# A change to a kernel

A Trainium2 kernel in raw Bass. Each change is traced through the code before it is run; then its result is given, and at the end why.

## The inputs

From the reference program:

~~~python
D_MODEL = 1024
BATCH = 1
SEQ = 512
DEPTH = 2
A_HEADS = 4
A_NOPE = 64
A_ROPE = 32
A_V = 64
Q_LORA = 192
KV_LORA = 128
ROPE_THETA = 10000.0
B_HEADS = 4
B_DIM = 64
DILATED_PATTERNS = ((128, 1), (512, 4), (2048, 16))
DIL_BLOCK = 128
C_HEADS = 4
C_DIM = 64
IDX_HEADS = 8
IDX_DIM = 32
IDX_TOPK_MAX = 256
D_HEADS = 4
D_QK = 32
D_V = 64
BRANCH_WIDTH = 256
MIX_WIDTH = 4 * BRANCH_WIDTH
NUM_BUCKETS = 32
MAX_DISTANCE = 2048
BIAS_HEADS = B_HEADS + C_HEADS + D_HEADS
Q_BLOCK = 128
NEG_INF = -1e30
EPS = 1e-6
SPLIT_SIZES = (
    Q_LORA, KV_LORA, A_ROPE, BRANCH_WIDTH,
    BRANCH_WIDTH, BRANCH_WIDTH, BRANCH_WIDTH, BRANCH_WIDTH,
    BRANCH_WIDTH, BRANCH_WIDTH, BRANCH_WIDTH, IDX_HEADS * IDX_DIM, IDX_DIM, IDX_HEADS, BRANCH_WIDTH,
    2 * D_HEADS * D_QK, 2 * D_HEADS * D_QK, D_HEADS * D_V, BRANCH_WIDTH,
)
IN_COLS = sum(SPLIT_SIZES)
kernel_name = "hybrid_mla_dilated_dsa_diff_parallel_heads"
_drawn_inputs = setup_inputs
def setup_inputs(seed: int = 0) -> dict:
    key = jax.random.key(seed)
    ks = jax.random.split(key, 12)
    nrm = jax.random.normal
    return {
        "x": nrm(ks[0], (BATCH, SEQ, D_MODEL), jnp.float32),
        "w_in": nrm(ks[1], (DEPTH, D_MODEL, IN_COLS), jnp.float32) * D_MODEL ** -0.5,
        "w_out": nrm(ks[2], (DEPTH, MIX_WIDTH, D_MODEL), jnp.float32) * MIX_WIDTH ** -0.5,
        "norm_pre": 1.0 + 0.05 * nrm(ks[3], (DEPTH, D_MODEL), jnp.float32),
        "norm_post": 1.0 + 0.05 * nrm(ks[4], (DEPTH, D_MODEL), jnp.float32),
        "mla_q_norm": 1.0 + 0.05 * nrm(ks[5], (DEPTH, Q_LORA), jnp.float32),
        "mla_kv_norm": 1.0 + 0.05 * nrm(ks[6], (DEPTH, KV_LORA), jnp.float32),
        "mla_w_uq": nrm(ks[7], (DEPTH, Q_LORA, A_HEADS * (A_NOPE + A_ROPE)), jnp.float32) * Q_LORA ** -0.5,
        "mla_w_ukv": nrm(ks[8], (DEPTH, KV_LORA, A_HEADS * (A_NOPE + A_V)), jnp.float32) * KV_LORA ** -0.5,
        "diff_lambda": 0.1 * nrm(ks[9], (DEPTH, 4, D_QK), jnp.float32),
        "diff_subln": 1.0 + 0.05 * nrm(ks[10], (DEPTH, D_V), jnp.float32),
        "rel_bias": 0.5 * nrm(ks[11], (NUM_BUCKETS, BIAS_HEADS), jnp.float32),
    }
def setup_inputs(seed=0):
    import zlib
    import numpy as np
    out = dict(_drawn_inputs(seed))
    spreads = {}
    factors = {'mla_q_norm': 3.823}
    for name, (base, spread) in spreads.items():
        noise = np.random.default_rng([zlib.crc32(name.encode()), seed]).standard_normal(out[name].shape)
        drawn = base * np.exp(spread * noise) if base else spread * noise
        out[name] = jnp.asarray(drawn.astype(out[name].dtype))
    for name, factor in factors.items():
        out[name] = (out[name] * factor).astype(out[name].dtype)
    return out
~~~

## The kernel

This version passes the check below. Parts that the changes do not touch are left out, as marked.

~~~python
from contextlib import ExitStack
import numpy as np
import concourse.bass as bass
from concourse import mybir
F32 = mybir.dt.float32
F32R = mybir.dt.float32r
ALU = mybir.AluOpType
ACT = mybir.ActivationFunctionType
AX_X = mybir.AxisListType.X
P = 128
DEPTH, SEQ, DM = 2, 512, 1024
NB = SEQ // P
KC = DM // P
HD = 64
HEADS = 4
A_QK, A_ROPE, QL, KVL = 96, 32, 192, 128
# ... lines 17 to 20 left out
EPS = 1e-6
# ... lines 22 to 52 left out
GO_W = DM // NGO
# ... lines 54 to 57 left out
SEL_BLOCKS = (3, 2, 1)
N_CONSTS = 12
TOPK_ROUNDS = 3 * TOPK // 8
BRANCHES = "DBCA"
# ... lines 62 to 71 stand in the diff
TOFF = [sum(P * (NB - k) for k in range(kb)) for kb in range(NB)]
HEAD_UNITS = [("u", 0), ("u", 1), ("unit", "cv", 0), ("u", 2), ("unit", "cv", 1), ("u", 3), ("unit", "cv", 2),
              ("unit", "cv", 3)]
FIRST_START = [("hmean", 0), ("hnorm", 0), ("u", 0), ("hmean", 1), ("half", 0), ("hnorm", 1), ("hmean", 2), ("u", 1),
               ("unit", "cv", 0), ("hnorm", 2), ("hmean", 3), ("half", 1), ("u", 2), ("unit", "cv", 1), ("hnorm", 3),
               ("half", 2), ("u", 3), ("unit", "cv", 2), ("half", 3), ("unit", "cv", 3)]
NEXT_START = [
# ... lines 79 to 81 left out
    [("u", 1), 3, ("hmean", 3), ("half", 0), ("unit", "cv", 0), ("half", 1), ("u", 2), ("hnorm", 3), ("unit", "cv", 1),
     ("half", 2), ("u", 3), ("unit", "cv", 2), ("half", 3), ("unit", "cv", 3)]
]
SCHEDULE = """
# ... lines 86 to 105 stand in the diff
    rounds = 0
    for words in SCHEDULE.replace("\n", ",").split(","):
        words = words.split()
        if not words:
            continue
        step = tuple(int(w) if w.isdigit() else w for w in words)
# ... lines 112 to 122 left out
        for tb in range(NB):
# ... lines 124 to 127 left out
SEQUENCE = sequence()
def units_of(step):
    k = step[0]
    if k == "u":
        return ["dve", "dve"]
    if k == "unit":
# ... lines 134 to 140 stand in the diff
    if k == "aup_head":
        return ["dve"]
    if k == "aup":
# ... lines 144 to 153 left out
UNIT_AT, UNIT_READER, UNIT_HIGH, UNIT_TURNED = {}, [], [], []
for _s in STEPS:
    UNIT_AT[_s] = len(UNIT_READER)
# ... lines 157 to 159 left out
NU = len(UNIT_READER)
def emptied(n, who):
    full, rest = divmod(n + 1, NU)
    return full * UNIT_READER.count(who) + UNIT_READER[:rest].count(who)
# ... lines 164 to 170 stand in the diff
NS_IDX = IDXH * (NB - 1)
NSJ = NB * sum(MAPS)
S_AT = [NB * sum(MAPS[:j]) for j in range(NJ + 1)]
NS = NS_IDX + NSJ
# ... lines 175 to 197 left out
    at = {("u", 2): [1], ("unit", "cv", 3): [2], ("y01",): [NGI + 3], ("y", 0): [NG]}
# ... lines 199 to 209 left out
def trunk(nc, x, w_in, w_out, norm_pre, norm_post, mla_q_norm, mla_kv_norm, mla_w_uq, mla_w_ukv,
# ... lines 211 to 217 left out
    with ExitStack() as ctx:
# ... lines 219 to 225 left out
        def at(name, room_name, shape, dt, skip=0):
            return nc.alloc_sbuf_tensor_at(name, shape, dt, offset=arena[room_name] + skip)
        KB = 1024
# ... lines 229 to 255 left out
        mix = at("mix", "uT", [P, 2, KC, SEQ], F32R)
        gate = at("gate", "gate", [P, KC, SEQ], F32)
        probs = [at(f"probs{i}", f"probs{i}", [P, PACK], F32) for i in range(4)]
        turned = [at(f"turned{i}", f"turned{i}", [P, PACK], F32) for i in range(2)]
# ... lines 260 to 267 left out
        staging = at("staging", "staging", [P, 2, 2, SEQ], F32R)
        tokq = [at(f"tokq{i}", "staging", [P, HEADS, A_QK], F32, skip=1536 * i) for i in range(2)]
        tokk = [at(f"tokk{i}", "staging", [P, HEADS, A_QK], F32, skip=3072 + 1536 * i) for i in range(2)]
        ropet = at("ropet", "staging", [P, HEADS, A_ROPE], F32, skip=6144)
# ... lines 272 to 282 stand in the diff
        mask = at("mask", "mask", [P, SEQ], F32)
        latq = at("latq", "latent", [P, 2, SEQ], F32)
        wuq = at("wuq", "wuq", [P, 2, HEADS * A_QK], F32)
        wukv = at("wukv", "wukv", [P, HEADS * P], F32)
# ... lines 287 to 298 left out
        wide = [at(f"wide{i}", "wide", [P, NB, 2, HD], F32, skip=2 * KB * i) for i in range(2)]
        tiny_at = [arena["small"]]
        def tiny(name, shape):
            n = (4 * int(np.prod(shape[1:])) + 31) // 32 * 32
            t = nc.alloc_sbuf_tensor_at(name, shape, F32, offset=tiny_at[0])
            tiny_at[0] += n
            assert tiny_at[0] <= top[0]
            return t
        ident = tiny("ident", [P, P])
# ... lines 308 to 310 left out
        best = tiny("best", [P, 8])
        negmax = tiny("negmax", [P, 4, 2, NB])
        sums = tiny("sums", [P, 4, 2, NB])
        inv = tiny("inv", [P, 4, 2, NB])
# ... lines 315 to 321 stand in the diff
        asum = tiny("asum", [P, 2, NB])
        lamdot = tiny("lamdot", [P, DEPTH, 2])
        neglam = tiny("neglam", [P, DEPTH])
        subln = tiny("subln", [P, DEPTH])
        gq = tiny("gq", [P, DEPTH, 2])
        gkv = tiny("gkv", [P, DEPTH])
        bank = ctx.enter_context(nc.psum_tensor("bank", [P, 8, 512], F32))
        WORK, SCORE, TURN, PV = 0, 2, 5, 7
        gspread = bank[:, TURN:TURN + 2, :].rearrange("p b c -> p (b c)")
        def unit_bank(n):
            l, i = divmod(n, NU)
            if UNIT_TURNED[i]:
                return SCORE + i % 2
            if i == NU - 1:
                return WORK + 1
            return WORK + (l * (NU - sum(UNIT_TURNED)) + i - sum(UNIT_TURNED[:i])) % 2
        def sem(name):
            return ctx.enter_context(nc.semaphore(name))
# ... lines 340 to 347 left out
        gpre_loaded, gpost_loaded, a_loaded = sem("gpre_loaded"), sem("gpost_loaded"), sem("a_loaded")
        w_loaded = [sem(f"w_loaded{i}") for i in range(SLOTS)]
        w_high_done, w_low_done = sem("w_high_done"), sem("w_low_done")
        half_loaded, half_high, half_low = sem("half_loaded"), sem("half_high"), sem("half_low")
        grow_loaded, gspread_ready = sem("grow_loaded"), sem("gspread_ready")
        squares_summed, means_ready, roots_ready = sem("squares_summed"), sem("means_ready"), sem("roots_ready")
        u_ready = sem("u_ready")
        unit_ready, high_written = sem("unit_ready"), sem("high_written")
        emptied_by = {"act": sem("emptied_by_act"), "dve": sem("emptied_by_dve")}
        parts_stored = [sem(f"parts_stored{i}") for i in range(2)]
        stack_loaded = [sem(f"stack_loaded{i}") for i in range(len(STACKED))]
        scores_ready, relu_done, index_added = sem("scores_ready"), sem("relu_done"), sem("index_added")
        select_done, bias_ready = sem("select_done"), sem("bias_ready")
        shifted, exp_done, probs_ready = sem("shifted"), sem("exp_done"), sem("probs_ready")
        asum_stored, asum_loaded = sem("asum_stored"), sem("asum_loaded")
# ... lines 363 to 369 stand in the diff
        vector_step, lam_exp = sem("vector_step"), sem("lam_exp")
        out_stored = sem("out_stored")
        def wait_unit_emptied(eng, n):
            who = UNIT_READER[n % NU]
            eng.wait_ge(emptied_by[who], emptied(n, who))
        def wait_w_loaded(eng, g):
            eng.wait_ge(w_loaded[g % SLOTS], 16 * sum(len(GROUPS[i % NG][1]) if i % NG < NGI else 1
                                                      for i in range(g % SLOTS, g + 1, SLOTS)))
        def wait_w_used(eng, g):
            l, i = divmod(g, NG)
            if i < NGI:
                eng.wait_ge(unit_ready, l * NU + LAST_UNIT[i] + 1)
            else:
                eng.wait_ge(y_ready, y_count(l, i - NGI, NB - 1))
        def jobs_scored(l, j):
# ... lines 385 to 394 stand in the diff
        ctx.enter_context(nc.allow_non_contiguous_dma(reason="norm weights of a few hundred elements, turned"))
        block = ctx.enter_context(nc.Block())
        @block.sync
        def _(sp):
# ... lines 399 to 416 left out
            def spread(row, n):
# ... lines 418 to 453 left out
            for l, step in SEQUENCE:
# ... lines 455 to 480 left out
                if step[0] == "unit" and step[1:] in STACKED:
                    s = STACKED.index(step[1:])
                    wait_unit_emptied(sp, l * NU + UNIT_AT[step])
                    before = 6 * l + s - 2
# ... lines 485 to 539 left out
                        sp.dma_start(out[0, tb * P:(tb + 1) * P, :], hX[:, tb, :]).then_inc(out_stored, 16)
            sp.wait_ge(out_stored, 16 * NB)
            sp.wait_ge(h_stored, 16 * NB * (DEPTH - 1))
        @block.gpsimd
# ... lines 544 to 549 stand in the diff
                    return
                if g == 1:
                    pool.wait_ge(w_low_done, 1)
                w = WIDTH[g % NG]
                s = g % SLOTS
                for k in range(0, KC, LOW_KS):
# ... lines 556 to 558 left out
                    ins = nc.gpsimd.tensor_tensor(w_low[:, s, ks, 0:w], w_raw[:, s, ks, 0:w],
                                                  w_high[:, s, ks, 0:w].bitcast(F32), ALU.subtract)
                ins.then_inc(w_low_done, 1)
            def root(r):
                pool.wait_ge(means_ready, r + 1)
# ... lines 564 to 567 left out
            for l, step in SEQUENCE:
# ... lines 569 to 572 left out
                if step[0] == "fill":
# ... lines 574 to 579 left out
                    for q in range(1, NB):
                        ins = nc.gpsimd.tensor_tensor(buf[:, POFF[q]:POFF[q] + WID[q]],
# ... lines 582 to 585 left out
        def _(act):
# ... lines 587 to 622 left out
            for l, step in SEQUENCE:
# ... lines 624 to 628 left out
                if (l, step) in ((0, ("hnorm", 0)), (0, ("u", 0))):
                    half = int(kind == "u")
                    ks, w = slice(4 * half, 4 * half + 4), WIDTH[0]
                    act.wait_ge(w_loaded[0] if half else half_loaded, 16 * len(GROUPS[0][1]))
                    nc.scalar.activation(w_high[:, 0, ks, 0:w], w_raw[:, 0, ks, 0:w], ACT.Copy
                                         ).then_inc(w_high_done if half else half_high, 1)
# ... lines 635 to 638 left out
                if kind == "unit":
                    name, c = step[1:]
                    n = l * NU + UNIT_AT[step]
                    b = bank[:, unit_bank(n), :]
                    scale = {"qi": 1 / 16, "dq": DQK ** -0.5, "cqq": HD ** -0.5, "bq": HD ** -0.5}.get(name, 1.0)
                    if step[1:] in STACKED:
                        s = STACKED.index(step[1:])
# ... lines 646 to 652 stand in the diff
                        act.wait_ge(scores_ready, l * NS + NS_IDX + S_AT[4])
                    act.wait_ge(unit_ready, n + 1)
                    if name in ("cv", "dv", "bv"):
# ... lines 656 to 658 left out
                        nc.scalar.activation(v[:, c, :], b[:, 0:256], ACT.Copy).then_inc(emptied_by["act"], 1)
                    elif step[1:] == ("cq", 0):
                        nc.scalar.activation(latq[:, 0, :], b, ACT.Copy).then_inc(emptied_by["act"], 1)
                    elif step[1:] == ("cq", 1):
                        nc.scalar.activation(latq[0:96, 1, :], b[0:96, :], ACT.Copy)
                        nc.scalar.activation(kidx[64:96, :], b[96:128, :], ACT.Copy)
                        nc.scalar.activation(kidx[0:32, :], b[96:128, :], ACT.Copy).then_inc(high_written, 1)
                    elif name == "ckv":
                        nc.scalar.activation(latkv[:], b, ACT.Copy).then_inc(emptied_by["act"], 1)
# ... lines 668 to 689 left out
                if kind == "scores":
                    j = step[1]
                    for i in range(step[2], step[3]):
# ... lines 693 to 695 left out
                        nc.scalar.activation(pr, pr, ACT.Exp, bias=negmax[:, j % 4, m, q:q + 1], scale=-1.0,
                                             accum_out=sums[:, j % 4, m, q:q + 1]).then_inc(exp_done, 1)
                if kind == "turn":
                    j, kb = step[1:]
                    jj = l * NJ + j
                    if kb == 0 and jj >= 2:
                        ll, before = divmod(jj - 2, NJ)
                        act.wait_ge(pv_ready, ll * NPV + PV_OF[before] + 1)
                    if kb == 0 and j == 0 and l > 0:
                        act.wait_ge(u_ready, (l + 1) * NB)
                    t = jj * NB + kb
                    w = P * (NB - kb)
# ... lines 708 to 723 stand in the diff
                    wait_unit_emptied(act, l * NU + UNIT_AT[("unit", "ckv", 0)])
                    nc.scalar.activation(sq[:, 0, :], latq[:, 0, :], ACT.Square)
                    nc.scalar.activation(sq[0:64, 1, :], latq[0:64, 1, :], ACT.Square)
                    nc.scalar.activation(sq[:, 2, :], latkv[:], ACT.Square).then_inc(lat_squared, 1)
                if kind == "asums":
                    n = l * NU + UNIT_AT[step]
                    act.wait_ge(unit_ready, n + 1)
                    nc.scalar.activation(arow[:], bank[:, unit_bank(n), :], ACT.Copy).then_inc(emptied_by["act"], 1)
                if kind == "aup":
# ... lines 733 to 735 left out
                    if tb == 0:
                        act.wait_ge(roots_ready, r + 1)
# ... lines 738 to 772 left out
        def _(dve):
            steps = [0]
            def after(ins):
                steps[0] += 1
                ins.then_inc(vector_step, 1)
                dve.wait_ge(vector_step, steps[0])
# ... lines 779 to 786 left out
            def norm_h(l, tb):
# ... lines 788 to 795 left out
                if tb >= 2:
                    dve.wait_ge(unit_ready, l * NU + UNIT_AT[("u", tb - 2)] + 2)
# ... lines 798 to 800 left out
            def low_u(l, tb):
                for half in range(2):
                    n = l * NU + UNIT_AT[("u", tb)] + half
                    dve.wait_ge(high_written, highs(n))
                    ks, ts = slice(4 * half, 4 * half + 4), slice(tb * P, (tb + 1) * P)
                    nc.vector.tensor_tensor(uT[:, 1, ks, ts], bank[:, unit_bank(n), :].rearrange("p (k t) -> p k t", k=4),
                                            uT[:, 0, ks, ts].bitcast(F32), ALU.subtract).then_inc(emptied_by["dve"], 1)
            after(nc.vector.memset(means[:], 1.0))
            def lambda_dots():
                pair = lamin[:].rearrange("p l (e t) d -> p l e t d", t=2)
                after(nc.vector.tensor_tensor(lampr[:], pair[:, :, :, 0, :], pair[:, :, :, 1, :], ALU.mult))
                nc.vector.tensor_reduce(lamdot[:], lampr[:], AX_X, ALU.add).then_inc(lam_dots, 1)
            def lambdas():
# ... lines 814 to 824 left out
            def normalise(l, j):
                dve.wait_ge(exp_done, l * NSJ + S_AT[j + 1])
                bufs = probs_buffers(j)
                i = j % 4
                if MAPS[j] == 2:
# ... lines 830 to 835 stand in the diff
                                                             coef[:, i, q:q + 1], probs[bufs[0]][:, sl],
                                                             ALU.mult, ALU.add)
                    ins.then_inc(probs_ready, 1)
                else:
                    nc.vector.reciprocal(inv[:, i, 0], sums[:, i, 0]).then_inc(inv_ready, 1)
            for l, step in SEQUENCE:
# ... lines 842 to 848 left out
                if (l, step) in ((0, ("hnorm", 0)), (0, ("u", 0))):
                    half = int(kind == "u")
# ... lines 851 to 864 left out
                if kind == "unit" and UNIT_READER[UNIT_AT[step]] == "dve":
# ... lines 866 to 870 left out
                    if name == "cq":
                        ins = nc.vector.tensor_tensor(kidx[32:64, :], b[96:128, :], kidx[0:32, :].bitcast(F32),
                                                      ALU.subtract)
                    elif name[0] == "g":
                        k = 2 * "abcd".index(name[1]) + c
                        ins = nc.vector.scalar_tensor_tensor(gate[:, k, :], gate[:, k, :], 1.0, b, ALU.add, ALU.mult)
                    else:
# ... lines 878 to 883 left out
                        ins = nc.vector.scalar_tensor_tensor(lo, b, scale, hi.bitcast(F32), ALU.mult, ALU.subtract)
                    ins.then_inc(emptied_by["dve"], 1)
                if kind == "idx":
                    h = step[1]
                    for q in SEL_BLOCKS:
# ... lines 889 to 892 left out
                        before = mask[:, SEQ - WID[q]:SEQ] if h == 0 else row
# ... lines 894 to 907 left out
                if kind == "scores":
                    j = step[1]
                    br, h = JOBS[j]
# ... lines 911 to 914 left out
                    elif last_user(j) is not None:
                        dve.wait_ge(turn_ready, NB * (l * NJ + last_user(j) + 1))
# ... lines 917 to 926 left out
                if kind == "norm":
                    normalise(l, step[1])
                if kind == "spread":
# ... lines 930 to 973 stand in the diff
                    dve.wait_ge(a_loaded, 48 * (l + 1))
                    nc.vector.tensor_scalar(wuq[:, 0, :], wuq[:, 0, :], gq[:, l, 0:1], A_QK ** -0.5, ALU.mult, ALU.mult)
                    nc.vector.tensor_scalar(wuq[0:QL - P, 1, :], wuq[0:QL - P, 1, :], gq[0:QL - P, l, 1:2],
                                            A_QK ** -0.5, ALU.mult, ALU.mult)
                    nc.vector.tensor_scalar(wukv[:], wukv[:], gkv[:, l:l + 1], None, ALU.mult).then_inc(a_folded, 1)
                    dve.wait_ge(asum_loaded, 32 * (l + 1))
                    after(nc.vector.tensor_scalar(means[:, r % 2, 0:4], asum[:, 0, :], 1.0 / QL, EPS, ALU.mult, ALU.add))
                    nc.vector.tensor_scalar(means[:, r % 2, 4:8], asum[:, 1, :], 1.0 / KVL, EPS, ALU.mult, ALU.add
                                            ).then_inc(means_ready, 1)
                    dve.wait_ge(unit_ready, n + 1)
# ... lines 984 to 991 left out
                if kind == "aup":
# ... lines 993 to 1009 left out
                    nc.vector.tensor_tensor(rot, rot, ropet[:], ALU.add).then_inc(tokq_ready, 1)
                if kind == "mix":
                    k = step[1]
                    dve.wait_ge(mix_high, l * KC + MIX_ORDER.index(k) + 1)
                    nc.vector.tensor_tensor(mix[:, 1, k, :], gate[:, k, :], mix[:, 0, k, :].bitcast(F32),
                                            ALU.subtract).then_inc(mix_low, 1)
                if kind == "y":
                    tb = step[1]
# ... lines 1018 to 1025 stand in the diff
                    r = ROOT_AT[l, ("y", tb)]
                    if tb == 0:
                        dve.wait_ge(gpost_loaded, 16 * (l + 1))
                    nc.vector.tensor_tensor(yg[:, tb, :], bank[:, 2 * tb:2 * tb + 2, :].rearrange("p b c -> p (b c)"),
                                            gpost[:], ALU.mult).then_inc(y_emptied, 1)
                    dve.wait_ge(roots_ready, r + 1)
                    dve.wait_ge(y_emptied, l * NB + tb + 1)
                    dve.wait_ge(h_loaded[tb], 16 * (l + 2))
                    nc.vector.scalar_tensor_tensor(hX[:, tb, :], yg[:, tb, :], roots[:, r, 0:1], hX[:, tb, :],
                                                   ALU.mult, ALU.add).then_inc(h_updated, 1)
        @block.tensor
        def _(pe):
            def work_bank(n):
                before = n - 1
# ... lines 1040 to 1044 left out
            def score_bank(l, i):
                n = l * NS + i
                if n >= 3:
                    ll, ii = divmod(n - 3, NS)
# ... lines 1049 to 1053 left out
            def turn_in(l, tb):
# ... lines 1055 to 1058 left out
                for half in range(2):
                    b = work_bank(n + half)
                    for k in range(4):
                        c = (4 * half + k) * P
                        ins = nc.tensor.transpose(b[:, k * P:(k + 1) * P], u[tb % 2][:, c:c + P], ident[:])
# ... lines 1064 to 1068 left out
            def output(l, c, tb, first=0, last=KC):
# ... lines 1070 to 1074 left out
                for i in range(first, last):
# ... lines 1076 to 1078 left out
                    ins = three(b, mix[:, 0, k, ts], mix[:, 1, k, ts], w_high[:, s, k, 0:GO_W],
# ... lines 1080 to 1089 left out
            for l, step in SEQUENCE:
# ... lines 1091 to 1148 left out
                if kind == "scores":
                    j = step[1]
                    br, h = JOBS[j]
# ... lines 1152 to 1158 left out
                    for i in range(step[2], step[3]):
# ... lines 1160 to 1162 left out
                        if br == "D":
                            st = dqk[h // 2]
                            pair = 2 * (h % 2) + m
                            ins = nc.tensor.matmul(b, st[0:96, 0, pair, qs], st[0:96, 1, pair, ks],
                                                   start=True, stop=True)
                        elif br == "A":
                            ins = nc.tensor.matmul(b, aqk[0:A_QK, 0, h, qs], aqk[0:A_QK, 1, h, ks],
                                                   start=True, stop=True)
                        else:
                            qk = cqk if br == "C" else bqk
                            rows = slice(HD * (h % 2), HD * (h % 2) + HD)
                            ins = three(b, qk[rows, 0, 0, h // 2, qs], qk[rows, 0, 1, h // 2, qs],
                                        qk[rows, 1, 0, h // 2, ks], qk[rows, 1, 1, h // 2, ks], True, True)
                        ins.then_inc(scores_ready, 1)
                if kind == "turn":
                    j, kb = step[1:]
# ... lines 1179 to 1188 left out
                    for q in range(kb, NB):
                        if kb == 0 and JOBS[j][0] != "D":
                            pe.wait_ge(exp_done, l * NSJ + S_AT[j] + q + 1)
                        ins = nc.tensor.transpose(bank[:, TURN + t % 2, (q - kb) * P:(q - kb + 1) * P],
                                                  buf[:, POFF[q] + kb * P:POFF[q] + (kb + 1) * P], ident[:])
                    ins.then_inc(turn_ready, 1)
                if kind == "pv":
                    i = step[1]
                    j = PV_JOBS[i][0]
                    br, h = JOBS[j]
                    v = values[1] if br == "C" else values[0]
# ... lines 1200 to 1237 stand in the diff
                                                  wide[step[1] % 2][:, q].rearrange("p h d -> p (h d)"), ident[:])
                    ins.then_inc(unit_ready, 1)
                if kind == "asums":
                    n = l * NU + UNIT_AT[step]
                    pe.wait_ge(lat_squared, l + 1)
# ... lines 1243 to 1245 left out
                    nc.tensor.matmul(b[0:HD, :], ones[0:QL - P, :], sq[0:QL - P, 1, :], start=False, stop=True
                                     ).then_inc(unit_ready, 1)
                if kind == "aup_head":
# ... lines 1249 to 1251 left out
                    for tb in range(NB):
                        ins = nc.tensor.transpose(b[:, tb * A_ROPE:(tb + 1) * A_ROPE],
# ... lines 1254 to 1266 left out
                if kind == "aturn":
                    tb = step[1]
                    n = l * NU + UNIT_AT[step]
                    for i, tok in enumerate((tokq, tokk)):
# ... lines 1271 to 1275 left out
                        for h in range(HEADS):
                            ins = nc.tensor.transpose(b[0:A_QK, h * P:(h + 1) * P], tok[tb % 2][:, h, :], ident[:])
# ... lines 1278 to 1318 left out
    inv = (np.float32(10000.0) ** (-np.arange(0, A_ROPE, 2, dtype=np.float32) / np.float32(A_ROPE))).astype(np.float32)
# ... lines 1320 to 1338 left out
~~~

## The check

Each version is built for the chip and then run in the instruction-level simulator with its race detector on. The run must end, and the outputs must be finite and agree with the reference within bounds. A version can fail by a data race, a semaphore race, a deadlock, NaN or inf, wrong values, a read of memory that it has not written, or a refusal by the build. The simulator fills memory that was never written with NaN and refuses most reads of bytes that still belong to an earlier tile.

## Change 1, to the kernel above

~~~diff
--- before.py
+++ after.py
@@ -62,10 +62,10 @@
 JOBS = [(b, h) for b in BRANCHES for h in range(HEADS)]
 NJ = len(JOBS)
 MAPS = [2 if b == "D" else 1 for b, _ in JOBS]
-PV_JOBS = [(j,) for j in range(HEADS)] + [(j, j + 1) for j in range(HEADS, NJ, 2)]
+PV_JOBS = [(j, j + 1) for j in range(0, NJ, 2)]
 PV_OF = {j: i for i, jobs in enumerate(PV_JOBS) for j in jobs}
 NPV = len(PV_JOBS)
-NWIDE = NPV - HEADS
+NPD = HEADS // 2
 WID = [P * (q + 1) for q in range(NB)]
 POFF = [P * q * (q + 1) // 2 for q in range(NB)]
 PACK = POFF[-1] + WID[-1]
@@ -86,20 +86,20 @@
     unit cq 0, unit cq 1, unit qi 0, unit qi 1, unit dq 0, idx 0, unit dq 1, idx 1, unit dv 0, idx 2, unit dv 1, idx 3, unit dv 2, idx 4, unit dv 3, idx 5, unit dk 0, idx 6, idx 7, topk 1, unit dk 1, topk 3, unit gd 0
     scores 0 0 2, topk 4, unit gd 1, scores 0 2 5, topk 2, unit gb 0, scores 0 5 7, scores 0 7 8, norm 0, unit gb 1, turn 0 0
     scores 1 0 1, scores 1 1 4, topk 2, turn 0 1, unit ckv 0, topk 1, scores 1 4 7, turn 0 2, turn 0 3, scores 1 7 8, topk 2
-    scores 2 0 2, norm 1, unit bq 0, scores 2 2 3, topk 1, unit bq 1, turn 1 0, turn 1 1, scores 2 3 6, pv 0, scores 2 6 8, norm 2, turn 1 2, turn 1 3, unit bk 0, turn 2 0, turn 2 1
-    scores 3 0 1, scores 3 1 4, turn 2 2, topk 4, unit bk 1, scores 3 4 6, pv 1, scores 3 6 8, turn 2 3, dsquares 0, norm 3, dscale 0, squares_a
-    scores 4 0 3, unit cqq 0, turn 3 0, dnorm 0, scores 4 3 4, topk 5, turn 3 1, pv 2, unit cqq 1, turn 3 2
-    scores 5 0 2, turn 3 3, topk 1, unit ck 0, turn 4 0, norm 4, turn 4 1, topk 1, scores 5 2 4, topk 1, turn 4 2, turn 4 3, topk 1, pv 3, topk 1, topk 1, topk 1, unit ck 1, topk 1
-    scores 6 0 1, unit bv 0, topk 1, unit bv 1, unit bv 2, norm 5, dsquares 1, scores 6 1 4, dscale 1, topk 1, turn 5 0, turn 5 1, asums, topk 1, topk 2, unit bv 3, topk 1, topk 1, topk 1, wide 4, dnorm 1
-    scores 7 0 3, topk 1, topk 2, turn 5 2, fill 8, norm 6, turn 5 3, topk 1, unit gc 0, fill 9, topk 3, scores 7 3 4, unit gc 1, norm 7, turn 6 0, fill 10, spread 4, fill 11, pv 4, turn 6 1, turn 6 2
-    scores 8 0 2, turn 6 3, turn 7 0, scores 8 2 4, wide 5, turn 7 1, unit ga 0, aload, turn 7 2, turn 7 3, spread 5, pv 5
+    scores 2 0 2, norm 1, unit bq 0, scores 2 2 3, topk 1, unit bq 1, turn 1 0, turn 1 1, scores 2 3 6, turn 1 2, turn 1 3, scores 2 6 8, norm 2, pv 0, unit bk 0, turn 2 0, turn 2 1, dsum 0
+    scores 3 0 1, scores 3 1 4, turn 2 2, topk 4, unit bk 1, scores 3 4 6, scores 3 6 8, turn 2 3, wide 0, norm 3, squares_a
+    scores 4 0 3, unit cqq 0, turn 3 0, spread 0, scores 4 3 4, topk 5, turn 3 1, unit cqq 1, turn 3 2
+    scores 5 0 2, turn 3 3, topk 1, pv 1, unit ck 0, turn 4 0, norm 4, turn 4 1, topk 1, scores 5 2 4, topk 1, dsum 1, turn 4 2, turn 4 3, topk 1, topk 1, topk 1, wide 1, topk 1, unit ck 1, topk 1
+    scores 6 0 1, unit bv 0, topk 1, unit bv 1, unit bv 2, norm 5, spread 1, scores 6 1 4, topk 1, turn 5 0, turn 5 1, asums, topk 1, topk 2, unit bv 3, topk 1, topk 1, topk 1, wide 2
+    scores 7 0 3, topk 1, topk 2, turn 5 2, fill 8, norm 6, turn 5 3, topk 1, unit gc 0, fill 9, topk 3, scores 7 3 4, unit gc 1, norm 7, turn 6 0, fill 10, spread 2, fill 11, pv 2, turn 6 1, turn 6 2
+    scores 8 0 2, turn 6 3, turn 7 0, scores 8 2 4, wide 3, turn 7 1, unit ga 0, aload, turn 7 2, turn 7 3, spread 3, pv 3
     scores 9 0 1, turn 8 0, turn 8 1, norm 8, aup_head, unit ga 1, mix 6, turn 8 2, scores 9 1 4, aup 0, turn 8 3, aup 1, turn 9 0, norm 9
-    scores 10 0 1, turn 9 1, aturn 0, wide 6, scores 10 1 4, aup 2
-    scores 11 0 1, turn 9 2, scores 11 1 4, norm 10, spread 6, turn 9 3, aturn 1, pv 6, aup 3, turn 10 0, aturn 2, turn 10 1, turn 10 2, mix 7, norm 11, turn 10 3, aturn 3, turn 11 0, turn 11 1, wide 7
+    scores 10 0 1, turn 9 1, aturn 0, wide 4, scores 10 1 4, aup 2
+    scores 11 0 1, turn 9 2, scores 11 1 4, norm 10, spread 4, turn 9 3, aturn 1, pv 4, aup 3, turn 10 0, aturn 2, turn 10 1, turn 10 2, mix 7, norm 11, turn 10 3, aturn 3, turn 11 0, turn 11 1, wide 5
     scores 12 0 2, scores 12 2 4
-    scores 13 0 2, spread 7, turn 11 2, turn 11 3, scores 13 2 4, norm 12, mix 3, pv 7, mix 2, turn 12 0, turn 12 1, turn 12 2, norm 13, turn 12 3, turn 13 0
-    scores 14 0 2, turn 13 1, wide 8, turn 13 2, scores 14 2 4
-    scores 15 0 1, norm 14, mix 4, mix 5, turn 13 3, scores 15 1 4, spread 8, norm 15, turn 14 0, pv 8, ya 0, wide 9, turn 14 1, turn 14 2, turn 14 3, turn 15 0, turn 15 1, spread 9, turn 15 2, turn 15 3, ya 2, pv 9, mix 0, mix 1, ya 1
+    scores 13 0 2, spread 5, turn 11 2, turn 11 3, scores 13 2 4, norm 12, mix 3, pv 5, mix 2, turn 12 0, turn 12 1, turn 12 2, norm 13, turn 12 3, turn 13 0
+    scores 14 0 2, turn 13 1, wide 6, turn 13 2, scores 14 2 4
+    scores 15 0 1, norm 14, mix 4, mix 5, turn 13 3, scores 15 1 4, spread 6, norm 15, turn 14 0, pv 6, ya 0, wide 7, turn 14 1, turn 14 2, turn 14 3, turn 15 0, turn 15 1, spread 7, turn 15 2, turn 15 3, ya 2, pv 7, mix 0, mix 1, ya 1
 """
 def layer_steps():
     st = list(HEAD_UNITS)
@@ -134,7 +134,7 @@
         if step[1] in ("cv", "dv", "bv", "ckv"):
             return ["act"]
         return ["act"] if step[1:] == ("cq", 0) else ["dve"]
-    if k in ("dnorm", "spread"):
+    if k in ("dsum", "spread"):
         return ["dve"]
     if k == "asums":
         return ["act"]
@@ -164,7 +164,7 @@
 def highs(n):
     full, rest = divmod(n + 1, NU)
     return full * UNIT_HIGH.count(True) + UNIT_HIGH[:rest].count(True)
-ROOTS = [(l, s) for l, s in SEQUENCE if s[0] in ("hmean", "dsquares", "aup_head", "y")]
+ROOTS = [(l, s) for l, s in SEQUENCE if s[0] in ("hmean", "dsum", "aup_head", "y")]
 ROOT_AT = {r: i for i, r in enumerate(ROOTS)}
 def y_count(l, c, tb):
     return l * NGO * NB + (c * NB + tb + 1 if c < 2 else 2 * NB + 2 * tb + c - 1)
@@ -272,11 +272,10 @@
         kr = at("kr", "staging", [P, NB, A_ROPE], F32, skip=6656)
         kr2 = at("kr2", "staging", [P, NB, A_ROPE], F32, skip=7168)
         krx = at("krx", "staging", [P, NB, A_ROPE], F32, skip=7680)
-        odsq = at("odsq", "staging", [P, NB, 2, HD], F32)
+        dsq = at("dsq", "staging", [P, SEQ], F32)
         sq = at("sq", "sq", [P, 3, SEQ], F32)
         arow = at("arow", "sq", [P, SEQ], F32)
         ones = at("ones", "sq", [P, HD], F32, skip=6 * KB)
-        od = at("od", "staging", [P, NB, 2, HD], F32, skip=2 * KB)
         select = at("select", "select", [P, PACK - P], F32)
         kidx = at("kidx", "kidx", [P, SEQ], F32R)
         strips = at("strips", "strips", [P, HEADS, SEQ], F32)
@@ -315,7 +314,9 @@
         coef = tiny("coef", [P, 4, NB])
         sumsq = tiny("sumsq", [P, NB])
         ysq = tiny("ysq", [P, NB, 2])
-        dsum = tiny("dsum", [P, 2 * NB])
+        desq = tiny("desq", [P, HEADS, NB])
+        ysum = tiny("ysum", [P, 1])
+        pairs = tiny("pairs", [P, 2])
         means = tiny("means", [P, 2, 8])
         roots = tiny("roots", [P, len(ROOTS), 8])
         minus_half = tiny("minus_half", [P, 8])
@@ -363,7 +364,7 @@
         inv_ready, wide_ready = sem("inv_ready"), sem("wide_ready")
         turn_ready, turn_emptied = sem("turn_ready"), sem("turn_emptied")
         pv_ready, pv_emptied = sem("pv_ready"), sem("pv_emptied")
-        od_ready, a_folded, lat_squared = sem("od_ready"), sem("a_folded"), sem("lat_squared")
+        d_squared, a_folded, lat_squared = sem("d_squared"), sem("a_folded"), sem("lat_squared")
         tokq_ready, kr_ready = sem("tokq_ready"), sem("kr_ready")
         mix_high, mix_low = sem("mix_high"), sem("mix_low")
         y_ready, y_squared, y_emptied = sem("y_ready"), sem("y_squared"), sem("y_emptied")
@@ -385,10 +386,10 @@
             return l * NSJ + S_AT[j + 1]
         def gate_of(i):
             br, h = JOBS[PV_JOBS[i][0]]
-            return 2 * "ABC".index(br) + h // 2
+            return 2 * "ABCD".index(br) + h // 2
         def wait_gated(eng, l, k):
             if k >= 6:
-                eng.wait_ge(emptied_by["dve"], emptied(l * NU + UNIT_AT[("dnorm", k - 6)], "dve"))
+                wait_unit_emptied(eng, l * NU + UNIT_AT[("spread", k - 6)])
             else:
                 j = {2: 5, 3: 7, 4: 9, 5: 11, 0: 13, 1: 15}[k]
                 eng.wait_ge(pv_emptied, l * NPV + PV_OF[j] + 1)
@@ -544,6 +545,10 @@
         def _(pool):
             nc.gpsimd.memset(minus_half[:], -0.5)
             nc.gpsimd.memset(ones_row[:], 1.0).then_inc(pool_ready, 1)
+            for half in range(2):
+                hs = slice(HD * half, HD * (half + 1))
+                for h in range(2):
+                    nc.gpsimd.memset(pairs[hs, h:h + 1], float(h == half))
             nc.gpsimd.memset(ones[:], 1.0).then_inc(pool_ready, 1)
             def low(g):
                 if g >= DEPTH * NG:
@@ -646,7 +651,7 @@
                         if s >= 2:
                             act.wait_ge(parts_stored[s % 2], 16 * (3 * l + s // 2))
                     if name in ("bv",):
-                        act.wait_ge(pv_ready, l * NPV + HEADS)
+                        act.wait_ge(pv_ready, l * NPV + NPD)
                     if name in ("bq", "bk"):
                         act.wait_ge(scores_ready, l * NS + NS_IDX + S_AT[2])
                     if name in ("cqq", "ck"):
@@ -708,16 +713,30 @@
                     act.wait_ge(turn_ready, t + 1)
                     nc.scalar.activation(turned[j % 2][:, TOFF[kb]:TOFF[kb] + w], bank[:, TURN + t % 2, 0:w],
                                          ACT.Copy).then_inc(turn_emptied, 1)
+                if kind == "pv" and step[1] < NPD:
+                    i = step[1]
+                    if l * NPD + i > 0:
+                        ll, before = divmod(l * NPD + i - 1, NPD)
+                        act.wait_ge(unit_ready, ll * NU + UNIT_AT[("dsum", before)] + 1)
+                    act.wait_ge(pv_ready, l * NPV + i + 1)
+                    nc.scalar.activation(dsq[:], bank[:, PV, :], ACT.Square).then_inc(d_squared, 1)
                 if kind == "wide":
                     i = step[1]
                     j = PV_JOBS[i][0]
-                    act.wait_ge(inv_ready, l * (NJ - HEADS) + j - HEADS + 2)
-                    if l * NWIDE + i - HEADS >= 2:
-                        ll, before = divmod(l * NWIDE + i - HEADS - 2, NWIDE)
-                        act.wait_ge(unit_ready, ll * NU + UNIT_AT[("spread", before + HEADS)] + 1)
-                    nc.scalar.activation(wide[i % 2][:].rearrange("p q h d -> p h q d"),
-                                         inv[:, j % 4:j % 4 + 2, 0, :].unsqueeze(3).to_broadcast([P, 2, NB, HD]),
-                                         ACT.Copy).then_inc(wide_ready, 1)
+                    if l * NPV + i >= 2:
+                        ll, before = divmod(l * NPV + i - 2, NPV)
+                        act.wait_ge(unit_ready, ll * NU + UNIT_AT[("spread", before)] + 1)
+                    if i < NPD:
+                        r = ROOT_AT[l, ("dsum", i)]
+                        act.wait_ge(roots_ready, r + 1)
+                        nc.scalar.activation(wide[i % 2][:].rearrange("p q h d -> p (q h) d"),
+                                             roots[:, r, :].unsqueeze(2).to_broadcast([P, 2 * NB, HD]),
+                                             ACT.Copy).then_inc(wide_ready, 1)
+                    else:
+                        act.wait_ge(inv_ready, l * (NJ - HEADS) + j - HEADS + 2)
+                        nc.scalar.activation(wide[i % 2][:].rearrange("p q h d -> p h q d"),
+                                             inv[:, j % 4:j % 4 + 2, 0, :].unsqueeze(3).to_broadcast([P, 2, NB, HD]),
+                                             ACT.Copy).then_inc(wide_ready, 1)
                 if kind == "squares_a":
                     if l > 0:
                         act.wait_ge(asum_stored, 32 * l)
@@ -830,6 +849,8 @@
                     after(nc.vector.reciprocal(inv[:, i], sums[:, i]))
                     after(nc.vector.scalar_tensor_tensor(coef[:, i], inv[:, i, 1], neglam[:, l:l + 1], sums[:, i, 0],
                                                          ALU.mult, ALU.mult))
+                    nc.vector.scalar_tensor_tensor(desq[:, j, :], sums[:, i, 0], EPS, sums[:, i, 0],
+                                                   ALU.mult, ALU.mult)
                     for q in range(NB):
                         sl = slice(POFF[q], POFF[q] + WID[q])
                         ins = nc.vector.scalar_tensor_tensor(probs[bufs[0]][:, sl], probs[bufs[1]][:, sl],
@@ -930,44 +951,33 @@
                     n = l * NU + UNIT_AT[step]
                     k = gate_of(step[1])
                     wait_unit_emptied(dve, l * NU + UNIT_AT[("unit", "g" + "abcd"[k // 2], k % 2)])
+                    if step[1] < NPD:
+                        dve.wait_ge(pv_emptied, l * NPV + step[1] + 1)
                     dve.wait_ge(unit_ready, n + 1)
                     nc.vector.tensor_tensor(gate[:, k, :], bank[:, unit_bank(n), :], gate[:, k, :], ALU.mult
                                             ).then_inc(emptied_by["dve"], 1)
                 if kind == "pv":
-                    j = PV_JOBS[step[1]][0]
-                    br, h = JOBS[j]
-                    dve.wait_ge(pv_ready, l * NPV + step[1] + 1)
-                    if br == "D":
-                        if h % 2 == 0 and (h > 0 or l > 0):
-                            dve.wait_ge(unit_ready, (l if h else l - 1) * NU + UNIT_AT[("dnorm", 0 if h else 1)] + 1)
-                        nc.vector.tensor_tensor(od[:, :, h % 2, :],
-                                                bank[:, PV, 0:NB * HD].rearrange("p (t d) -> p t d", d=HD),
-                                                inv[:, j % 4, 0, :].unsqueeze(2).to_broadcast([P, NB, HD]),
-                                                ALU.mult).then_inc(pv_emptied, 1)
+                    k = gate_of(step[1])
+                    if step[1] < NPD:
+                        wait_unit_emptied(dve, l * NU + UNIT_AT[("unit", "gd", k % 2)])
+                        dve.wait_ge(pv_ready, l * NPV + step[1] + 1)
+                        nc.vector.scalar_tensor_tensor(gate[:, k, :], bank[:, PV, :], subln[:, l:l + 1],
+                                                       gate[:, k, :], ALU.mult, ALU.mult).then_inc(pv_emptied, 1)
                     else:
-                        k = gate_of(step[1])
+                        dve.wait_ge(pv_ready, l * NPV + step[1] + 1)
                         wait_unit_emptied(dve, l * NU + UNIT_AT[("spread", step[1])])
                         nc.vector.scalar_tensor_tensor(gate[:, k, :], bank[:, PV, :], 0.5, gate[:, k, :],
                                                        ALU.mult, ALU.mult).then_inc(pv_emptied, 1)
-                if kind == "dsquares":
+                if kind == "dsum":
+                    i = step[1]
+                    n = l * NU + UNIT_AT[step]
                     r = ROOT_AT[l, step]
-                    dve.wait_ge(pv_emptied, l * NPV + 2 * step[1] + 2)
-                    after(nc.vector.tensor_tensor(odsq[:], od[:], od[:], ALU.mult))
-                    after(nc.vector.tensor_reduce(dsum[:].rearrange("p (t h) -> p t h", h=2), odsq[:], AX_X, ALU.add))
-                    nc.vector.tensor_scalar(means[:, r % 2, :], dsum[:], 1.0 / HD, EPS, ALU.mult, ALU.add
-                                            ).then_inc(means_ready, 1)
-                if kind == "dscale":
-                    r = ROOT_AT[l, ("dsquares", step[1])]
-                    dve.wait_ge(roots_ready, r + 1)
-                    nc.vector.tensor_tensor(od[:], od[:],
-                                            roots[:, r, :].rearrange("p (t h) -> p t h", h=2).unsqueeze(3)
-                                            .to_broadcast([P, NB, 2, HD]), ALU.mult).then_inc(od_ready, 1)
-                if kind == "dnorm":
-                    n = l * NU + UNIT_AT[step]
-                    k = 6 + step[1]
                     dve.wait_ge(unit_ready, n + 1)
-                    nc.vector.scalar_tensor_tensor(gate[:, k, :], bank[:, unit_bank(n), :], subln[:, l:l + 1],
-                                                   gate[:, k, :], ALU.mult, ALU.mult).then_inc(emptied_by["dve"], 1)
+                    nc.vector.scalar_tensor_tensor(means[:, r % 2, :].rearrange("p (t h) -> p t h", h=2),
+                                                   bank[:, unit_bank(n), 0:2 * NB].rearrange("p (t h) -> p t h", h=2),
+                                                   1.0 / HD, desq[:, 2 * i:2 * i + 2, :].rearrange("p h t -> p t h"),
+                                                   ALU.mult, ALU.add).then_inc(means_ready, 1)
+                    nc.vector.tensor_copy(ysum[:], bank[:, unit_bank(n), 0:1]).then_inc(emptied_by["dve"], 1)
                 if kind == "aup_head":
                     n = l * NU + UNIT_AT[step]
                     r = ROOT_AT[l, ("aup_head",)]
@@ -1018,8 +1028,8 @@
                     r = ROOT_AT[l, step]
                     dve.wait_ge(y_squared, (l + 1) * NB + l * NB + tb + 1)
                     dve.wait_ge(roots_ready, r - 1)
-                    after(nc.vector.tensor_tensor(dsum[:, 0:1], ysq[:, tb, 0:1], ysq[:, tb, 1:2], ALU.add))
-                    nc.vector.tensor_scalar(means[:, r % 2, 0:1], dsum[:, 0:1], 1.0 / DM, EPS,
+                    after(nc.vector.tensor_tensor(ysum[:], ysq[:, tb, 0:1], ysq[:, tb, 1:2], ALU.add))
+                    nc.vector.tensor_scalar(means[:, r % 2, 0:1], ysum[:], 1.0 / DM, EPS,
                                             ALU.mult, ALU.add).then_inc(means_ready, 1)
                 if kind == "hupdate":
                     tb = step[1]
@@ -1200,38 +1210,33 @@
                     pe.wait_ge(turn_emptied, (l * NJ + PV_JOBS[i][-1] + 1) * NB)
                     if l * NPV + i > 0:
                         pe.wait_ge(pv_emptied, l * NPV + i)
+                    if i == 0 and l > 0:
+                        pe.wait_ge(d_squared, l * NPD)
+                    if 0 < i <= NPD:
+                        pe.wait_ge(d_squared, l * NPD + i)
                     if h == 0:
                         ready = {"D": ("unit", "dv", NB - 1), "C": ("unit", "cv", NB - 1),
                                  "B": ("unit", "bv", NB - 1), "A": ("aup", NB - 1)}[br]
                         wait_unit_emptied(pe, l * NU + UNIT_AT[ready] + int(br == "A"))
-                    if br == "D":
-                        hs = slice(HD * h, HD * (h + 1))
-                        tr = turned[j % 2]
-                        for q in range(NB):
-                            for kb in range(q + 1):
-                                a = TOFF[kb] + (q - kb) * P
-                                ins = nc.tensor.matmul(bank[:, PV, HD * q:HD * (q + 1)], tr[:, a:a + P], v[:, kb, hs],
-                                                       start=kb == 0, stop=kb == q)
-                    else:
-                        for kb in range(NB):
-                            for half in range(2):
-                                hs = slice(HD * (h + half), HD * (h + half + 1))
-                                tr = turned[(j + half) % 2]
-                                ins = nc.tensor.matmul(bank[HD * half:HD * (half + 1), PV, kb * P:SEQ], v[:, kb, hs],
-                                                       tr[:, TOFF[kb]:TOFF[kb] + P * (NB - kb)],
-                                                       start=kb == 0, stop=kb == NB - 1)
+                    for kb in range(NB):
+                        for half in range(2):
+                            hs = slice(HD * (h + half), HD * (h + half + 1))
+                            tr = turned[(j + half) % 2]
+                            ins = nc.tensor.matmul(bank[HD * half:HD * (half + 1), PV, kb * P:SEQ], v[:, kb, hs],
+                                                   tr[:, TOFF[kb]:TOFF[kb] + P * (NB - kb)],
+                                                   start=kb == 0, stop=kb == NB - 1)
                     ins.then_inc(pv_ready, 1)
-                if kind == "dnorm":
-                    n = l * NU + UNIT_AT[step]
-                    pe.wait_ge(od_ready, 2 * l + step[1] + 1)
+                if kind == "dsum":
+                    n = l * NU + UNIT_AT[step]
+                    pe.wait_ge(d_squared, l * NPD + step[1] + 1)
                     b = work_bank(n)
-                    for tb in range(NB):
-                        ins = nc.tensor.transpose(b[:, tb * P:(tb + 1) * P],
-                                                  od[:, tb].rearrange("p h d -> p (h d)"), ident[:])
+                    for q in range(NB):
+                        ins = nc.tensor.matmul(b[:, 2 * q:2 * q + 2], dsq[:, q * P:(q + 1) * P], pairs[:],
+                                               start=True, stop=True)
                     ins.then_inc(unit_ready, 1)
                 if kind == "spread":
                     n = l * NU + UNIT_AT[step]
-                    pe.wait_ge(wide_ready, l * NWIDE + step[1] - HEADS + 1)
+                    pe.wait_ge(wide_ready, l * NPV + step[1] + 1)
                     b = work_bank(n)
                     for q in range(NB):
                         ins = nc.tensor.transpose(b[:, q * P:(q + 1) * P],
~~~

### Trace

**1. The diff, hunk by hunk.**
- Constants: `PV_JOBS` becomes 8 pairs, so NPV=8, NPD=2.
- SCHEDULE: pv/wide/spread renumbered; `dsum 0/1`, `wide 0/1`, `spread 0/1` replace dsquares/dscale/dnorm.
- `units_of`, `ROOTS`: `dsum` is a dve unit and a root.
- SBUF: `dsq` [128,512] at staging+0; tiny `desq`, `ysum`, `pairs`; semaphore `d_squared` replaces `od_ready`.
- `gate_of`, `wait_gated`: D gives k=6,7, gated by spread 0/1.
- Pool: four memsets of `pairs`.
- ACT: bv wait on `pv_ready`; new Square of `bank[:, PV, :]` into `dsq`; wide reads `roots` for i<2.
- DVE: `desq` write; spread waits `pv_emptied`; D pv reads `bank[:, PV, :]`; dsum writes `means`, `ysum`; y uses `ysum`.
- PE: `d_squared` waits; D pv takes the paired form; dsum matmuls; `wide_ready` count.

**2. Index bookkeeping.** PV_JOBS = (0,1),(2,3),…,(14,15); JOBS 0–3 are D, 4–7 B, 8–11 C, 12–15 A. `gate_of(0)` = 2·3+0 = 6, `gate_of(1)` = 7, `gate_of(2)` = 2, `gate_of(7)` = 1. `wait_gated` for k=2 uses PV_OF[5]=2, so `pv_emptied` ≥ 3; k=1 uses PV_OF[15]=7, so ≥ 8. One DVE increment per pv step gives those values. The ACT turn wait for jj=2 is `pv_ready` ≥ PV_OF[0]+1 = 1; the schedule has `pv 0` before `turn 2 0`. For jj=4 it is ≥ 2, with `pv 1` before `turn 4 0`. The bv wait is `pv_ready` ≥ 2, and `pv 1` precedes `unit bv 0`. These counts agree.

**3. PE's pv write to bank 7.** For pv 0, layer 0: wait `turn_emptied` ≥ 8, which `turn 1 3` gives before `pv 0`. Matmuls write partitions 0–63 and 64–127, columns kb·128:512; kb=0 has `start=True` and covers all 512 columns in each half's own quadrants, so neither half clears the other's bits and every byte of the bank is written. Does a later pv overwrite before both readers finish? pv 1 waits `pv_emptied` ≥ 1 and `d_squared` ≥ 1; pv 2 waits ≥ 2 and ≥ 2; pv 0 of layer 1 waits `pv_emptied` ≥ 8 and `d_squared` ≥ 2; pv 2 of layer 1 waits `d_squared` ≥ 4. The write-after-read is closed by `pe.wait_ge(d_squared, l * NPD + i)`.

**4. The two readers of bank 7 for pv 0 and pv 1.**
- ACT: `act.wait_ge(pv_ready, l * NPV + i + 1)` then `nc.scalar.activation(dsq[:], bank[:, PV, :], ACT.Square).then_inc(d_squared, 1)`. For l=0, i=0 the only wait in the block is `pv_ready` ≥ 1.
- DVE: `wait_unit_emptied(dve, … ("unit","gd",0))`, `dve.wait_ge(pv_ready, 1)`, then `scalar_tensor_tensor(gate[:, 6, :], bank[:, PV, :], subln…)` with `.then_inc(pv_emptied, 1)`.

Does anything order these two reads? The DVE block has no wait on `d_squared`; the `pv` branch of the ACT block has no wait on `pv_emptied`. An indirect chain would need an earlier wait on one engine that depends on the other's read. Both engines walk `SEQUENCE` in the same order, and waits before `pv 0` concern steps before it. ACT's extra wait for i=1 is on `unit_ready` of dsum 0, an event from before pv 1. Both reads are released by the same `pv_ready` increment and cover bank 7, all 128 partitions, all 512 columns. The Trainium skill, "PSUM — Partial Sum Buffer", states that two different engines on one bank and quadrant at once raise `PSUM_COLLISION`, ScalarE read against VectorE read included, with wrong data for the readers. The old code had DVE as the sole reader here. This is an unordered pair on one bank, four times per run (pv 0, pv 1, both layers), first at pv 0 of layer 0.

**5. `dsq` in staging.** It takes bytes 0–2047 of the region, where `staging[:, 0, 0, :]` and `tokq0` also lie. ACT writes it at pv 0 and pv 1. ACT also writes high parts for STACKED units, guarded by `parts_stored`; a DMA reads those parts out. The new Square has no `parts_stored` wait. The old `od` write on DVE had none either, but sat on another engine, so that settles nothing. STACKED has six members (`6 * l + s`); its definition and the staging writes are left out, so whether the last store is ordered before the Square cannot be traced. The read side: PE dsum waits `d_squared` ≥ l·2+i+1 (1, 2, 3, 4); the next Square waits `unit_ready` ≥ that dsum unit+1. For l=1, i=0, `divmod(1,2)` = (0,1), dsum 1 of layer 0. Closed.

**6. `pairs`.** Memsets cover [0:64,0]=1, [0:64,1]=0, [64:128,0]=0, [64:128,1]=1, ahead of the `ones` memset that carries the second `pool_ready` increment. They write disjoint elements, all before the dsum matmul reads. PE's wait on `pool_ready` is in lines left out; other chains through `w_low_done`, incremented by later Pool instructions, also exist. Open but minor.

**7. dsum on PE and DVE.** Four fp32 matmuls, lhsT `dsq[:, q*128:(q+1)*128]` [128,128], rhs `pairs` [128,2], output [128,2] at columns 2q: each is a single start/stop group, so clearing bits leaves earlier columns' data intact. DVE reads columns 0:8 as (t,h) with one PSUM input, and `desq[:, 2i:2i+2, :]` transposed to (t,h). `desq[:, j]` is written in `norm j` with no semaphore; `norm 1` and `norm 3` precede `dsum 0` and `dsum 1`. Later combines in the same block increment `probs_ready`, which chains through turn, pv and Square to the `unit_ready` that DVE waits on, so the read is ordered. The `tensor_copy(ysum…)` carries the `emptied_by["dve"]` increment after the means read on the in-order queue. The `means[:, r % 2]` write has no `roots_ready` wait; the removed dsquares block had none printed either, and for `dsum 0` of layer 0 the previous same-parity root is hmean 2, consumed by `hnorm 2` long before.

**8. Values.** Old: y = pv·inv0, scale (mean(y²)+EPS)^-½. New: pv·(mean(pv²)+EPS·s0²)^-½, equal after dividing through by s0; `desq` = s0·EPS·s0. `roots[:, r, :]` is (t,h), matching `wide` as "(q h) d"; the spread transpose puts (h,d) on partitions, matching the pv output. `subln` was applied over the same 128 partitions in dnorm. The arithmetic agrees.

**9. wide and spread.** `wide_ready` is now incremented 8 times per layer in order 0…7; PE spread i waits l·8+i+1. wide 2 waits `unit_ready` of spread 0, which precedes it; wide 0 waits `roots_ready` after `dsum 0`; `inv_ready` for wide 2 is 0+4−4+2 = 2, met by `norm 5`. DVE spread 0 waits `pv_emptied` ≥ 1 before rewriting `gate[:, 6]`. `inv[:, 0]` is no longer read by pv, so no new overwrite hazard. No cycle appears.

**10. Space.** Removed `dsum` 32 B; added 64+32+32 B, growth 96 B; the total cannot be formed from the printed lines.

**11. Weighing.** Counts, values and deadlock checks close. The fault of step 4 is present on every schedule as a missing order: ACT and DVE read PSUM bank 7 off one `pv_ready` increment at pv 0 of layer 0. The staging question of step 5 is only possible and would be the same class. The forecast is a PSUM bank conflict reported as a data race.

Verdict before the run: it fails with a data race (chance of passing: 14 in 100).

### Result

The version failed with a data race.

~~~text
RaceCondition: Serialization hazard (Pool instruction with Q7 core 4 writing SBUF partitions 64-79 then Pool instruction with Q7 core 0 writing SBUF partitions 64-79): the earlier instruction is Pool instruction #5 and engine Pool is only synchronized with Pool instructions through #4 when the current instruction issues; two Q7 cores both reading, or both writing, the same 16 SBUF partitions at the same time can corrupt data and hang the Pool engine (seen on trn2 hardware). Make the Pool engine wait for the earlier instruction's completion before it issues the current one.
Earlier instruction:
I-430 :  PL Memset out=[dt.float32@minus_half_122_set:[[8, 128], [1, 8]]] mode=Const constant=3204448256 
Current instruction:
I-434 :  PL Memset out=[dt.float32@pairs_119_set+128:[[2, 64], [1, 1]]] mode=Const constant=0 
~~~

## Trying a fix

The earlier instruction, I-430 (Pool #5), is `memset(minus_half[:], -0.5)`: 128 partitions from 0, so core 4 writes 64-79. The current one, I-434, is the third memset of `pairs`, `pairs[64:128, 0:1]` with constant 0; its offset +128 is 64 rows of 2. Cores count from the operand's start partition, so core 0 writes 64-79. Pool has waited only through #4. The added `pairs` loop set this off. `memset(ones[:], 1.0)` after it meets the same clash in reverse. A repair can separate both sides, or keep partition-64 writes off Pool. Two Pool waits and a new increment would serve; the vector engine has no Q7 cores and needs neither.

~~~diff
--- before.py
+++ after.py
@@ -546,8 +546,4 @@
             nc.gpsimd.memset(minus_half[:], -0.5)
             nc.gpsimd.memset(ones_row[:], 1.0).then_inc(pool_ready, 1)
-            for half in range(2):
-                hs = slice(HD * half, HD * (half + 1))
-                for h in range(2):
-                    nc.gpsimd.memset(pairs[hs, h:h + 1], float(h == half))
             nc.gpsimd.memset(ones[:], 1.0).then_inc(pool_ready, 1)
             def low(g):
@@ -825,4 +821,8 @@
                     nc.vector.tensor_tensor(uT[:, 1, ks, ts], bank[:, unit_bank(n), :].rearrange("p (k t) -> p k t", k=4),
                                             uT[:, 0, ks, ts].bitcast(F32), ALU.subtract).then_inc(emptied_by["dve"], 1)
+            for half in range(2):
+                hs = slice(HD * half, HD * (half + 1))
+                for h in range(2):
+                    nc.vector.memset(pairs[hs, h:h + 1], float(h == half))
             after(nc.vector.memset(means[:], 1.0))
             def lambda_dots():
~~~

Pool returns to its former three memsets, all without a start at partition 64, and no count changes. The vector engine writes `pairs` before the `means` memset that `after` waits on. PE's order behind it likely rests on `probs_ready` in a left-out wait, as `desq` does. The larger risk is a second fault: ScalarE's Square and VectorE's D `pv` read bank 7 off one `pv_ready` increment, with no order between them. That makes the run slightly less likely to pass than to fail. Chance of passing: 44 in 100.

The patched version failed with a data race.

~~~text
PsumBankConflict: PSUM bank conflict (core 0): Activation READ(bank) and the earlier DVE READ(bank) both use PSUM bank 7, partitions 0-31, and nothing orders them: the earlier instruction is DVE instruction #171 and engine Activation is only synchronized with DVE instructions through #163. Two engines may not access one 2048-byte PSUM bank within the same 32-partition quadrant at the same time, reads included and whether or not their bytes overlap (here partitions 0-127 on DVE and 0-127 on Activation): the bank is one single-ported RAM per partition and the hardware does not arbitrate. On trn2 the NEFF runs to completion and NRT reports TRAINIUM_NC_ERROR_TYPE_PSUM_COLLISION (NRT_EXEC_COMPLETED_WITH_ERR, code 1004), a colliding read can return corrupted data and a colliding Activation or DVE write is mostly dropped; measured for every pairing of a PE write, an Activation read or write and a DVE read or write in one block, clean across quadrants and across banks. Order the two with a semaphore wait, or put them on different banks. (neuron-cc's scheduler fences such pairs, in a pass con
~~~

### A second try, on top of the first

The first fault is gone: no Pool message remains, and the fault it hid, the one of step 4, now shows. Bank 7 is `PV`. ScalarE's read is `activation(dsq[:], bank[:, PV, :], ACT.Square)`. VectorE's read, DVE #171, is likely the D branch of `pv`, `scalar_tensor_tensor(gate[:, k, :], bank[:, PV, :], subln...)`. One `pv_ready` increment frees both, and Activation is synchronized with DVE only through #163. The added Square set it off, since DVE was the only reader before. A repair must put one read behind the completion of the other. `d_squared` already marks the Square's end and rises once per D pair, so a DVE wait for `l * NPD + step[1] + 1` does so. An ACT wait on `pv_emptied` would serve too, but would hold the Square, and with it `dsum`, behind the gate product. The other `pv` jobs have no Square.

~~~diff
--- before.py
+++ after.py
@@ -962,4 +962,5 @@
                         wait_unit_emptied(dve, l * NU + UNIT_AT[("unit", "gd", k % 2)])
                         dve.wait_ge(pv_ready, l * NPV + step[1] + 1)
+                        dve.wait_ge(d_squared, l * NPD + step[1] + 1)
                         nc.vector.scalar_tensor_tensor(gate[:, k, :], bank[:, PV, :], subln[:, l:l + 1],
                                                        gate[:, k, :], ALU.mult, ALU.mult).then_inc(pv_emptied, 1)
~~~

The counts 1, 2, 3, 4 match the Squares of both layers, all from one in-order engine. The Square waits only for this `pv` and an earlier `dsum`, so no cycle arises, and the product starts after ACT has read. Remaining risks lie in left-out lines: `dsq` over the staging parts, `wide` written earlier in the layer than before, and PE's order behind the `pairs` memsets. None shows a definite break, so passing is the likelier outcome. Chance of passing: 68 in 100.

The patched version passed the check.

The last run confirms both repairs together, in the simulator; the patched version was not run on a chip. It cures both faults: Pool no longer writes `pairs`, and VectorE's read of bank 7 waits for the end of ScalarE's. PE's own `d_squared` waits before `pv` are now implied by `pv_emptied`. "A repair must put one read behind" is too strong: the message also allows different banks.

## Why change 1 failed

The first rule comes from the message: two Q7 cores must not both write, or both read, the same 16 SBUF partitions unsynchronised, even in different tensors. The Trainium skill, "GPSIMD Engine Reference", agrees that consecutive Pool instructions are no barrier between cores. On trn2 such a meeting has been seen to corrupt data and hang the engine; whether the cores meet depends on timing. Before the change, no printed neighbour of the `minus_half` memset started at partition 64.

The second rule is that of step 4: two engines' reads of one bank and quadrant need an order. A single reader protected D's `pv` before.

The trace in hindsight. The verdict, a data race, was right, but the run stopped at another one first. Step 4, the unordered reads of bank 7, holds and was the second fault, as the run after the first patch showed.

Step 6 is false in "Open but minor": the `pairs[64:128, 0:1]` memset is in the reported race; the step compared elements within `pairs` and not the neighbouring `minus_half` memset. Step 11 is false in "The forecast is a PSUM bank conflict": the first message was the Pool hazard.

Steps 5, 6 and 10 left questions on left-out lines. The patched version leaves `dsq` and the space unchanged and passed, which closes step 5 in the simulator and step 10 at the build; it moves the memsets of step 6 to another engine, so PE's order behind the Pool ones was never tested.

To carry over. When a change adds a Pool instruction whose operand starts at another partition than those of its neighbours, look at the Pool instructions before and after it. Where two of them give the same 16 partitions to different cores, both writing or both reading, in any tensor, there must be a completion wait or an explicit drain between them; disjoint bytes did not satisfy the checker here.
